# A change to a kernel

A Trainium2 kernel in Tile. Each change is traced through the code before it is run; then its result is given, and at the end why.

## The inputs

From the reference program:

~~~python
D_MODEL = 1024
BATCH = 1
SEQ = 256
DEPTH = 2
CHUNK = 64
MEM_LEN = 256
Q_BLOCK = 128
N_MIXERS = 2
DA_HEADS = 6
DA_HEAD_DIM = 64
DA_WIDTH = DA_HEADS * 2 * DA_HEAD_DIM
HG_HEADS = 6
HG_KEY_DIM = 128
HG_VAL_DIM = 128
HG_KEY_WIDTH = HG_HEADS * HG_KEY_DIM
HG_VAL_WIDTH = HG_HEADS * HG_VAL_DIM
MEM_HEADS = 4
MEM_HEAD_DIM = 64
MEM_WIDTH = MEM_HEADS * MEM_HEAD_DIM
MIX_WIDTH = DA_WIDTH + MEM_WIDTH
D_FF_DENSE = 2816
N_EXPERTS = 8
TOP_K = 2
D_FF_EXPERT = 3584
EPS = 1e-6
MASK_VALUE = -1e30
N_A = (DEPTH + 1) // 2
N_B = DEPTH // 2
F32 = jnp.float32
RET_HEADS = 4
RET_DK = 256
RET_DV = 512
RET_CHUNK = 128
MLA_HEADS = 8
MLA_NOPE = 128
MLA_ROPE = 64
MLA_V = 128
MLA_Q_RANK = 256
MLA_KV_RANK = 256
ATTN_Q_BLOCK = 128
MOBA_HEADS = 16
MOBA_DH = D_MODEL // MOBA_HEADS
MOBA_BLOCK = 256
MOBA_TOPK = 3
MOBA_Q_CHUNK = 32
ROPE_THETA = 10000.0
LN_EPS = 1e-5
RMS_EPS = 1e-6
NEG = -1e30
DN_ALPHA = (2.0 * DEPTH) ** 0.25
DN_BETA = (8.0 * DEPTH) ** -0.25
N_ODD = DEPTH // 2
def setup_inputs(seed=0):
    out = dict(first_inputs(seed))
    for name, value in second_inputs(seed + 1).items():
        if name != "x":
            out[name + "_2"] = value
    for name, value in third_inputs(seed + 2).items():
        if name != "x":
            out[name + "_3"] = value
    return out
def setup_inputs(seed=0):
    import zlib
    import numpy as np
    out = dict(_drawn_inputs(seed))
    spreads = {}
    factors = {'a_mem_norm': 8.0,
     'b_out_norm': 3.324,
     'b_mem_norm': 8.0,
     'q_norm_even_2': 8.0,
     'kv_norm_even_2': 8.0,
     'norm_post_3': 2.958,
     'mlstm_conv_b_3': 2.692}
    for name, (base, spread) in spreads.items():
        noise = np.random.default_rng([zlib.crc32(name.encode()), seed]).standard_normal(out[name].shape)
        drawn = base * np.exp(spread * noise) if base else spread * noise
        out[name] = __import__('jax').numpy.asarray(drawn.astype(out[name].dtype))
    for name, factor in factors.items():
        out[name] = (out[name] * factor).astype(out[name].dtype)
    return out
~~~

## The kernel

This version passes the check below. Parts that the changes do not touch are left out, as marked.

~~~python
import math
from contextlib import ExitStack
import numpy as np
import concourse.bass as bass
import concourse.tile as tile
from concourse import mybir
from concourse._compat import with_exitstack
F32 = mybir.dt.float32
FR = mybir.dt.float32r
BF = mybir.dt.bfloat16
I32 = mybir.dt.int32
U32 = mybir.dt.uint32
# ... lines 13 to 16 left out
MUL, ADD, SUB, MAX, MIN = ALU.mult, ALU.add, ALU.subtract, ALU.max, ALU.min
P = 128
S = 256
D = 1024
# ... lines 21 to 23 left out
def constants():
    i = np.arange(P)
    c = {}
    c["ident"] = f32(np.eye(P))
# ... lines 28 to 64 left out
class Kern:
    def __init__(self, ctx, tc, ins, cst, out):
# ... lines 67 to 69 left out
        self.V, self.A, self.G, self.T = nc.vector, nc.scalar, nc.gpsimd, nc.tensor
        self.n = 0
        mk = lambda name, bufs, **k: ctx.enter_context(tc.tile_pool(name=name, bufs=bufs, **k))
        self.cp = mk("cp", 1)
        self.xp = mk("xp", 1)
        self.wp = mk("wp", 1)
        self.kp = mk("kp", 1)
        self.sm = mk("sm", 4)
        self.tp = mk("tp", 1)
        self.ps = mk("ps", 1, space=bass.MemoryType.PSUM)
# ... lines 80 to 86 stand in the diff
        if not self.spreading:
            self.spreading = True
            for _ in range(min(n, len(self.later))):
                self.later.pop(0)()
            self.spreading = False
    def nm(self, s="t"):
        self.n += 1
        return f"{s}{self.n}"
    def small(self, n, dtype=F32, tag=None):
        return self.sm.tile([P, n], dtype, name=self.nm("s"), tag=tag or f"s{n}", bufs=6)
    def w2(self, shape=(P, 512), dtype=F32, tag="w2", bufs=None):
        return self.tp.tile(list(shape), dtype, name=self.nm("w"), tag=tag, bufs=bufs or self.NW)
    def bank(self, tag, shape=(P, 512), dtype=F32):
        return self.ps.tile(list(shape), dtype, name=self.nm("p"), tag="mm" if tag == "mm" else "q", bufs=4)
    def load(self, dst, src, eng=None):
        (eng or self.nc.sync).dma_start(dst, src)
    def const(self, name, pool=None, shape=None, dtype=F32):
        t = (pool or self.cp).tile(list(shape or self.c[name].shape), dtype, name=self.nm("c"))
        self.load(t, self.c[name])
        return t
    def bcast(self, src, n, pool, eng=None):
        t = pool.tile([P, n], F32, name=self.nm("b"))
        self.load(t, bass.AP(tensor=src.tensor, offset=src.offset, ap=[[0, P], [1, n]]), eng)
        return t
    def setup(self):
        self.ident = self.const("ident")
        self.gains = {}
        self.mem = self.load_mem()
    def load_mem(self):
        mem = self.big("kl", (P, 2, D))
        for m in range(2):
            self.load(mem[:, m], self.i["mem"][0, m * P:(m + 1) * P, :])
        return mem
    def columns(self, specs, pool=None):
# ... lines 121 to 130 left out
        for g in groups:
            tot = g[-1][3] + g[-1][2]
            r = self.w2((P, P))
            for key, ap, n, at in g:
                self.load(r[at:at + n, :], bass.AP(tensor=ap.tensor, offset=ap.offset, ap=[[P, n], [1, P]]))
            pt = self.bank("tp")
            self.T.transpose(pt[:, :tot], r[:tot, :], self.ident[:tot, :tot])
            t = pool.tile([P, tot], F32, name=self.nm("g"))
            self.V.tensor_copy(t, pt[:, :tot])
            for key, ap, n, at in g:
                self.gains[key] = t[:, at:at + n]
    def rsq(self, v, scale=1.0, eps=0.0, mk=None):
        V = self.V
        n = v.shape[1]
        h, y, t = (mk() if mk else self.small(n, tag=f"r{n}") for _ in range(3))
        V.tensor_scalar(y, v, float(scale), float(eps), op0=MUL, op1=ADD)
        V.tensor_scalar(h, y, -0.5, None, op0=MUL)
        V.tensor_scalar(y.bitcast(I32), y.bitcast(I32), 1, None, op0=ALU.arith_shift_right)
# ... lines 149 to 163 left out
    def ktile(self):
        a = self.kp.tile([P, 8, S], FR, name=self.nm("kh"), tag="kh", bufs=self.NK)
        b = self.kp.tile([P, 8, S], FR, name=self.nm("kl"), tag="kl", bufs=self.NK)
        return a, b
    def big(self, which, shape, dtype=F32):
        return self.kp.tile(list(shape), dtype, name=self.nm("big"), tag=which, bufs=self.NK)
    def to_k(self, src, nk, kt, k0=0, gain=None, bias=None, scale=1.0):
        hi, lo = kt
        step = 1 if gain is not None else 2
        for k in range(0, nk, step):
            kk = min(step, nk - k)
            pt = self.bank("tp")
            pv = pt.rearrange("p (k t) -> p k t", t=S)
            for j in range(kk):
                for m in range(2):
                    self.T.transpose(pv[:, j, m * P:(m + 1) * P], src[:, m, (k + j) * P:(k + j + 1) * P], self.ident)
            h, l = hi[:, k0 + k:k0 + k + kk], lo[:, k0 + k:k0 + k + kk]
            if bias is not None:
# ... lines 182 to 188 left out
            elif gain is not None:
# ... lines 190 to 192 left out
            elif scale != 1.0:
                self.A.activation(h, pv[:, :kk], AF.Copy, scale=scale)
                self.V.scalar_tensor_tensor(l, pv[:, :kk], scale, h.bitcast(F32), op0=MUL, op1=SUB)
            else:
                self.A.activation(h, pv[:, :kk], AF.Copy)
                self.V.tensor_tensor(l, pv[:, :kk], h.bitcast(F32), SUB)
    def slot(self):
        pool, n = self.added
        self.turn = (self.turn + 1) % (self.NRAW + n)
# ... lines 202 to 209 stand in the diff
            wi = ap.shape[1]
            self.load(rv[:, :, at:at + wi], ap.rearrange("(k p) c -> p k c", p=P))
            at += wi
# ... lines 213 to 219 stand in the diff
        self.V.tensor_tensor(lo, raw, hi.bitcast(F32), SUB)
        self.spread(self.pace)
        return hi.rearrange("p (k c) -> p k c", k=nk), lo.rearrange("p (k c) -> p k c", k=nk)
    def linear(self, kts, nkt, parts, w, ms=((0, P), (P, P)), bias=None, k_first=0):
        out = [self.bank("mm") for _ in ms]
        step = max(1, min(nkt, 2048 // w))
        if bias is not None:
            for o, (a, n) in zip(out, ms):
                self.T.matmul(o[:n, :w], self.ones2[:, :n], bias, start=True, stop=False)
        for k0 in range(0, nkt, step):
            nk = min(step, nkt - k0)
            wh, wl = self.weights([ap[k0 * P:(k0 + nk) * P, :] for ap in parts], nk, w)
            for o, (a, n) in zip(out, ms):
                for k in range(nk):
                    kh, kl = kts[(k0 + k) // 8]
                    kk = (k0 + k) % 8
                    first, last = k0 + k == 0 and bias is None, k0 + k == nkt - 1
                    self.T.matmul(o[:n, :w], kh[:, kk, a:a + n], wh[:, k], start=first, stop=False)
                    self.T.matmul(o[:n, :w], kh[:, kk, a:a + n], wl[:, k], start=False, stop=False)
                    self.T.matmul(o[:n, :w], kl[:, kk, a:a + n], wh[:, k], start=False, stop=last)
        return out
    def linear_fm(self, kt, ap):
        wh, wl = self.weights([ap], 8, S)
        o = self.bank("mm", (P, 2, S))
        for b in range(2):
            sl = slice(b * P, (b + 1) * P)
            for k in range(8):
                self.T.matmul(o[:, b], wh[:, k, sl], kt[0][:, k], start=(k == 0), stop=False)
                self.T.matmul(o[:, b], wh[:, k, sl], kt[1][:, k], start=False, stop=False)
                self.T.matmul(o[:, b], wl[:, k, sl], kt[0][:, k], start=False, stop=(k == 7))
        return o
    def split_bias(self):
        b = self.w2((120, 124))
        hi = self.w2((120, 124), FR, tag="w1", bufs=2)
        self.load(b, self.i["b_in_3"][0].rearrange("(r c) -> r c", r=120))
        self.V.tensor_copy(hi, b)
        self.V.tensor_tensor(b, b, hi.bitcast(F32), SUB)
        dp = self.ctx.enter_context(self.tc.tile_pool(name="dp", bufs=1, space=bass.MemoryType.DRAM))
        self.brow = dp.tile([2, 14880], F32, name="brow")
        self.load(self.brow[0].rearrange("(r c) -> r c", r=120), hi.bitcast(F32))
        self.load(self.brow[1].rearrange("(r c) -> r c", r=120), b)
    def bias_rows(self, cols):
        r = self.p3.tile([2, 512], FR, name=self.nm("br"), tag="br", bufs=2)
        at = 0
        for c, w in cols:
            self.load(r[:, at:at + w].bitcast(F32), self.brow[:, c:c + w])
            at += w
        return r[:, :at]
    def residual(self, kts, nkt, W):
        for n in range(2):
            o = self.linear(kts, nkt, [W[:, n * 512:(n + 1) * 512]], 512)
            for m in range(2):
                xs = self.x[:, m, n * 512:(n + 1) * 512]
                self.V.tensor_tensor(xs, xs, o[m], ADD)
    def softmax_rows(self, s, G, p, sums):
        nb = self.small(G)
        self.V.tensor_reduce(nb, s, AX.X, MAX, negate=True)
        for g in range(G):
            self.A.activation(p[:, g], s[:, g], AF.Exp, bias=nb[:, g:g + 1], accum_out=sums[:, g:g + 1])
    def causal(self, m, heads, po, dv, sums):
        nk = P * (m + 1)
        G = 512 // nk
        T = self.T
        for h0 in range(0, len(heads), G):
            hs = heads[h0:h0 + G]
            n = len(hs)
            s = self.bank("at", (P, G, nk))
            for j, (qk, _) in enumerate(hs):
                for i, (q, k) in enumerate(qk):
                    T.matmul(s[:, j], q[:, m * P:(m + 1) * P], k[:, :nk], start=(i == 0), stop=False)
                T.matmul(s[:, j, m * P:], self.identb, self.causal_b, start=False, stop=True)
            p = self.w2((P, G, nk))
            self.softmax_rows(s[:, :n], n, p, sums[:, h0:h0 + n])
# ... lines 293 to 296 left out
    def mem_attention(self, kT, v, qT, cat, at):
        for m in range(2):
            o = self.bank("at")
            rr = self.small(4)
            for j in range(2):
                s = self.bank("at", (P, 2, S))
                sl = slice(64 * j, 64 * j + 64)
                for b in range(2):
                    self.T.matmul(s[:, b], qT[sl, b, m * P:(m + 1) * P], kT[sl, b, :], start=True, stop=True)
                p = self.w2((P, 2, S))
                sums = self.small(2)
                self.softmax_rows(s, 2, p, sums)
                self.V.reciprocal(rr[:, j:4:2], sums)
# ... lines 310 to 318 left out
    def transposed(self, blocks, eng=None, bufs=None, tag="w2"):
        pt = self.bank("tp", (P, 4, P))
        for j, b in enumerate(blocks):
            self.T.transpose(pt[:, j], b, self.ident)
# ... lines 323 to 329 left out
    def mem_side(self, pool, gain, W):
        mem = self.mem or self.load_mem()
        self.mem = None
        r = self.rsq(self.sumsq(mem, D), 1.0 / D, 1e-6)
        mk = self.ktile()
        self.to_k(mem, 8, mk, gain=self.gains[gain])
# ... lines 336 to 344 left out
    def fm(self, src, nb, dst, scale=None, offs=None):
        offs = offs or [b * P for b in range(nb)]
        for b0 in range(0, nb, 2):
# ... lines 348 to 350 left out
            for b in range(n):
                for m in range(2):
                    self.T.transpose(pv[:, b, m * P:(m + 1) * P], src[:, m, offs[b0 + b]:offs[b0 + b] + P], self.ident)
            if scale is None:
# ... lines 355 to 357 left out
    def block1_mix_a(self):
        I, V, A, T, tc = self.i, self.V, self.A, self.T, self.tc
        with tc.tile_pool(name=self.nm("pa"), bufs=1) as pool:
            W = I["a_w_in"][0]
            self.added = (pool, 1)
            kT_m, v_m = self.mem_side(pool, "a_mem_norm", I["a_w_mem_kv"][0])
            for m in range(2):
                self.load(self.x[:, m], I["x"][0, m * P:(m + 1) * P, :])
            dist = self.const("dist", pool)
            lv = pool.tile([P, 4, 64], F32, name="lamv")
            for j, n in enumerate(("a_lam_q1", "a_lam_k1", "a_lam_q2", "a_lam_k2")):
                ap = I[n]
                self.load(lv[:, j], bass.AP(tensor=ap.tensor, offset=ap.offset, ap=[[0, P], [1, 64]]))
# ... lines 371 to 380 left out
            xk = self.ktile()
            self.to_k(self.x, 8, xk, gain=self.gains["a_norm_mix"])
            rstd = self.rsq(self.sumsq(self.x, D), 1.0 / D, 1e-6)
            ck = self.ktile()
            rq = self.small(2)
            V.tensor_scalar(rq, rstd, 0.125, None, op0=MUL)
            o = self.linear([xk], 8, [W[:, 2304:2560]], 256)
# ... lines 388 to 395 left out
            for g in range(3):
# ... lines 397 to 400 left out
                for j in range(3):
                    c0 = 768 * j + S * g
                    o = self.linear([xk], 8, [W[:, c0:c0 + S]], S)
                    t = v if j == 2 else qk[j]
                    for m in range(2):
                        A.activation(t[:, m], o[m][:, :S], AF.Copy, scale=(rq if j == 0 else rstd)[:, m:m + 1])
# ... lines 407 to 409 left out
                for m in range(2):
                    nk = P * (m + 1)
                    sb = self.big("kh" if m == 0 else "kl", (P, 2, 2, S))
                    for j in range(2):
                        s = self.bank("at", (P, 2, S))
                        sl = slice(64 * j, 64 * j + 64)
                        for h in range(2):
                            T.matmul(s[:, h, :nk], qT[sl, h, m * P:(m + 1) * P], kT[sl, h, :nk], start=True, stop=True)
                        for h in range(2):
                            slope = 2.0 ** (-8.0 * (2 * g + h + 1) / 6)
                            V.scalar_tensor_tensor(sb[:, h, j, :nk], dist[:, m, :nk], -slope, s[:, h, :nk],
# ... lines 421 to 423 left out
                    nb, sums = self.small(4), self.small(4)
                    for h in range(2):
                        V.tensor_reduce(nb[:, 2 * h:2 * h + 2], sb[:, h, :, :nk], AX.X, MAX, negate=True)
                        for j in range(2):
                            A.activation(sb[:, h, j, :nk], sb[:, h, j, :nk], AF.Exp, bias=nb[:, 2 * h + j:2 * h + j + 1],
                                         accum_out=sums[:, 2 * h + j:2 * h + j + 1])
                    r = self.small(4)
                    V.reciprocal(r, sums)
                    V.tensor_copy(r0, r[:, 0:4:2])
                    aa = self.w2((P, 2, S))
                    for h in range(2):
                        cf = self.small(1)
                        V.scalar_tensor_tensor(cf, sums[:, 2 * h:2 * h + 1], neglam, r[:, 2 * h + 1:2 * h + 2],
                                               op0=MUL, op1=MUL)
                        V.scalar_tensor_tensor(aa[:, h, :nk], sb[:, h, 1, :nk], cf, sb[:, h, 0, :nk], op0=MUL, op1=ADD)
# ... lines 439 to 445 left out
            self.residual([ck], 8, I["a_w_out"][0])
            self.added = (None, 0)
    def head_rms(self, po, H, r0, gain, dst, gate=None):
        V, A = self.V, self.A
# ... lines 450 to 453 left out
        if r0 is not None:
# ... lines 455 to 457 left out
        if r0 is not None:
            V.tensor_tensor(f, f, r0, MUL)
        for h in range(H):
            V.scalar_tensor_tensor(dst[:, h * P:(h + 1) * P], po[:, h * P:(h + 1) * P], f[:, h:h + 1],
                                   gain if gate is None else gate[:, h * P:(h + 1) * P], op0=MUL, op1=MUL)
    def block1_dense(self):
        I, V, A = self.i, self.V, self.A
        W, Wd = I["dense_w_gate_up"][0], I["dense_w_down"][0]
        F = 2816
        xk = self.ktile()
        self.to_k(self.x, 8, xk, gain=self.gains["dense_norm"])
        rstd = self.rsq(self.sumsq(self.x, D), 1.0 / D, 1e-6)
        hk = [self.ktile() for _ in range(3)]
        self.swiglu([xk], W, F, rstd, hk, ((0, P), (P, P)))
        self.residual(hk, F // P, Wd)
    def swiglu(self, kts, W, F, rstd, hk, ms):
        V, A, T = self.V, self.A, self.T
        f = 0
        while f < F:
            w = min(512, F - f)
            nb = w // P
            go = self.linear(kts, 8, [W[:, f:f + w]], w, ms)
            uo = self.linear(kts, 8, [W[:, F + f:F + f + w]], w, ms)
            for m, (a, n) in enumerate(ms):
                sg = self.w2((P, 512))
                sc = 1.0 if rstd is None else rstd[:n, m:m + 1]
                A.activation(sg[:n, :w], go[m][:n, :w], AF.Silu, scale=sc)
                V.scalar_tensor_tensor(sg[:n, :w], uo[m][:n, :w], sc, sg[:n, :w], op0=MUL, op1=MUL)
                pt = self.bank("tp", (P, 4, P))
                for b in range(nb):
                    T.transpose(pt[:, b, :n], sg[:n, b * P:(b + 1) * P], self.ident[:n, :n])
                k0 = f // P
                b = 0
                while b < nb:
                    kt, kk = hk[(k0 + b) // 8], (k0 + b) % 8
                    e = min(nb - b, 8 - kk)
                    h, l = kt[0][:, kk:kk + e, a:a + n], kt[1][:, kk:kk + e, a:a + n]
                    A.activation(h, pt[:, b:b + e, :n], AF.Copy)
                    V.tensor_tensor(l, pt[:, b:b + e, :n], h.bitcast(F32), SUB)
                    b += e
            f += w
    def block1_mix_b(self):
        I, V, A, T, G, tc = self.i, self.V, self.A, self.T, self.G, self.tc
        with tc.tile_pool(name=self.nm("pb"), bufs=1) as pool:
            W = I["b_w_in"][0]
            stage = self.big("kh", (P, 2, 8, P))
            self.load(stage, self.c["levels"])
            levels = self.big("kl", (P, 2, 8, P), FR)
            V.tensor_copy(levels, stage)
            stage = self.big("kh", (P, 7 * 64 + P))
            self.load(stage, self.c["levsel"])
# ... lines 509 to 513 left out
            xk = self.ktile()
            self.to_k(self.x, 8, xk, gain=self.gains["b_norm_mix"])
            rstd = self.rsq(self.sumsq(self.x, D), 1.0 / D, 1e-6)
            rq = self.small(2)
            V.tensor_scalar(rq, rstd, 0.125, None, op0=MUL)
            ck = self.ktile()
            fz = self.big("kh", (P, 2, 768))
            kk = self.big("kl", (P, 2, 768))
            for n in range(2):
                o = self.linear([xk], 8, [W[:, 768 + 384 * n:768 + 384 * (n + 1)]], 384)
                for m in range(2):
                    sl = slice(384 * n, 384 * (n + 1))
                    z, k = fz[:, m, sl], kk[:, m, sl]
                    A.activation(z, o[m][:, :384], AF.Copy, scale=rstd[:, m:m + 1])
                    A.activation(k, z, AF.Abs)
                    A.activation(k, k, AF.Exp, scale=-1.0)
            o = self.linear([xk], 8, [W[:, 3072:3328]], S)
# ... lines 531 to 533 left out
            ln = self.big("kh", (P, 2, 768))
# ... lines 535 to 538 left out
            fh = self.big("kh", (P, 2, 768), FR)
# ... lines 540 to 547 left out
            for g in range(3):
# ... lines 549 to 552 left out
                o = self.linear([xk], 8, [W[:, c0:c0 + S], W[:, 1536 + c0:1536 + c0 + S]], 512)
                for m in range(2):
                    A.activation(q[:, m], o[m][:, :S], AF.Copy, scale=rstd[:, m:m + 1])
                    A.activation(v[:, m], o[m][:, S:], AF.Copy, scale=rstd[:, m:m + 1])
                o = self.linear([xk], 8, [W[:, 2304 + c0:2304 + c0 + S]], S)
                for m in range(2):
                    A.activation(gt[:, m], o[m][:, :S], AF.Copy, scale=rstd[:, m:m + 1])
# ... lines 560 to 570 left out
                for h in range(2):
                    at = pool.tile([P, 3, P], F32, name=self.nm("at"), tag="at", bufs=2)
                    ats.append(at)
                    V.memset(at, 0.0)
                    fs = slice(c0 + h * P, c0 + (h + 1) * P)
                    for half in range(2):
                        e = pool.tile([P, 2, 4, P], F32, name=self.nm("e"), tag="e", bufs=2)
                        for m in range(2):
                            d = self.bank("at", (P, 4, P))
                            for f in (fh, fl):
                                T.matmul(d, f[:, m, fs], levels[:, m, 4 * half:4 * half + 4], start=f is fh, stop=f is fl)
# ... lines 582 to 602 left out
                    for m in range(2):
                        ts = slice(m * P, (m + 1) * P)
# ... lines 605 to 609 left out
                for h, at in enumerate(ats):
                    hs = slice(h * P, (h + 1) * P)
# ... lines 612 to 617 left out
            self.residual([ck], 8, I["b_w_out"][0])
    def moe(self):
        I, V, A, T, G, tc = self.i, self.V, self.A, self.T, self.G, self.tc
        E, F = 8, 3584
        with tc.tile_pool(name=self.nm("pe"), bufs=1) as pool:
# ... lines 623 to 625 left out
            self.load(rt, I["moe_router"][0].rearrange("(k p) e -> p k e", p=P))
            gr = self.big("kl", (P, D))
            self.load(gr, bass.AP(tensor=I["moe_norm"].tensor, offset=I["moe_norm"].offset, ap=[[0, P], [1, D]]))
            gain = self.gains["moe_norm"]
            V.tensor_tensor(rt, rt, gain.unsqueeze(2).to_broadcast([P, 8, E]), MUL)
            lp = [self.bank("mm") for _ in range(2)]
            for k in range(0, 8, 2):
                pt = self.bank("tp", (P, 2, S))
                for j in range(2):
                    for m in range(2):
                        T.transpose(pt[:, j, m * P:(m + 1) * P], self.x[:, m, (k + j) * P:(k + j + 1) * P], self.ident)
# ... lines 637 to 641 left out
            rstd = self.rsq(self.sumsq(self.x, D), 1.0 / D, 1e-6)
            sel = pool.tile([P, 2, E], F32, name="sel")
            cmb = pool.tile([P, 2, E], F32, name="cmb")
            for m in range(2):
                lg, mx, fx = self.small(E), self.small(8), self.small(8)
                ix = self.small(8, U32, tag="ix")
                V.tensor_scalar(lg, lp[m][:, :E], rstd[:, m:m + 1], None, op0=MUL)
# ... lines 649 to 674 left out
            V.tensor_copy(mi, most)
            t = self.big("kh", (P, 2, D))
            th, tl = (pool.tile([P, 2, D], FR, name=self.nm("t")) for _ in range(2))
            for m in range(2):
                V.scalar_tensor_tensor(t[:, m], self.x[:, m], rstd[:, m:m + 1], gr, op0=MUL, op1=MUL)
                A.activation(th[:, m], t[:, m], AF.Copy)
# ... lines 681 to 690 stand in the diff
        V, A, T = self.V, self.A, self.T
        pool, th, tl, sel, cmb, rk, iota = self.moe_state
        def places():
            g = pool.tile([P, 2, 2, P], FR, name=self.nm("g"), tag="g", bufs=2)
            for m in range(2):
                for j in range(2):
                    V.tensor_scalar(g[:, m, j], iota[:, base:base + P], rk[:, m, e + j:e + j + 1], sel[:, m, e + j:e + j + 1],
# ... lines 698 to 708 left out
        def back(j):
            gf = out["g"].bitcast(F32)
            pt = self.bank("tp", (P, 4, P))
            for m in range(2):
                T.transpose(pt[:, m], gf[:, m, j], self.ident)
# ... lines 714 to 722 left out
    def expert_slots(self, base):
        I, V, A, T, G = self.i, self.V, self.A, self.T, self.G
        E, F = 8, 3584
        got = {}
        for f in self.gather(0, base, got):
            f()
        for e in range(E):
            j = e % 2
            if j == 0:
                cur, got = got, {}
            elif e < E - 1:
                self.later += self.gather(e + 1, base, got)
            self.pace = 1
            W, Wd = I["moe_w_gate_up"][0, e], I["moe_w_down"][0, e]
            xk = tuple(t[:, :, j * P:(j + 1) * P] for t in cur["x"])
            gT, w = cur["back", j]
            hk = [self.ktile() for _ in range(2)]
            halves = [(a[:, :, s:s + P], b[:, :, s:s + P]) for a, b in hk for s in (0, P)]
            self.swiglu([xk], W, F, None, halves, ((0, P),))
            for n in range(2):
                o = self.linear(halves, F // P, [Wd[:, n * 512:(n + 1) * 512]], 512, ((0, P),))[0]
                yh, yl = self.w2(dtype=FR), self.w2(dtype=FR)
                A.activation(yh, o, AF.Copy, scale=w)
                V.scalar_tensor_tensor(yl, o, w, yh.bitcast(F32), op0=MUL, op1=SUB)
                def scatter(m, n=n, yh=yh, yl=yl, gT=gT):
                    o = self.bank("tp")
                    T.matmul(o, gT[:, m], yh, start=True, stop=False)
                    T.matmul(o, gT[:, m], yl, start=False, stop=True)
                    xs = self.x[:, m, n * 512:(n + 1) * 512]
                    V.tensor_tensor(xs, xs, o, ADD)
                self.later += [lambda m=m, f=scatter: f(m) for m in range(2)]
            if e == E - 1:
                self.spread(len(self.later))
        self.pace = 0
    def angles(self):
        I, V, A = self.i, self.V, self.A
        self.cos = self.bp.tile([P, 2, 160], F32, name="cos")
        self.sin = self.bp.tile([P, 2, 160], F32, name="sin")
        inv = self.w2((P, 160))
        c = self.c["inv"]
        self.load(inv, bass.AP(tensor=c.tensor, offset=c.offset, ap=[[0, P], [1, 160]]))
        pi = self.small(2, I32, tag="posi")
        self.load(pi, I["positions_2"][0].rearrange("(m p) -> p m", p=P))
# ... lines 766 to 770 left out
        big = 12582912.0
# ... lines 772 to 775 left out
        V.tensor_scalar(k, a, 1.0 / two_pi, big, op0=MUL, op1=ADD)
        V.tensor_scalar(k, k, -big, None, op0=ADD)
# ... lines 778 to 786 left out
        V, G = self.V, self.G
# ... lines 788 to 797 left out
        self.A.activation(dst, o, AF.Copy, scale=scale)
        th = self.w2((P, n))
        self.A.activation(th, dst, AF.Tanh, scale=0.5)
        self.V.scalar_tensor_tensor(dst, th, 1.0, dst, op0=ADD, op1=MUL)
    def block2_even(self):
        I, V, A, T, G, tc = self.i, self.V, self.A, self.T, self.G, self.tc
        W = I["w_in_even_2"][0]
        fn = self.big("kl", (P, D))
        self.load(fn, bass.AP(tensor=I["final_norm"].tensor, offset=I["final_norm"].offset, ap=[[0, P], [1, D]]))
        with tc.tile_pool(name=self.nm("pv"), bufs=1) as pool:
            f4 = lambda *sh: pool.tile([P, *sh], F32, name=self.nm("f"), tag="f4", bufs=6)
            f2 = lambda *sh: pool.tile([P, *sh], F32, name=self.nm("f"), tag="f2", bufs=4)
            xk = self.ktile()
            self.to_k(self.x, 8, xk, gain=self.gains["final_norm"])
            rstd = pool.tile([P, 2], F32, name="rstd")
            V.tensor_copy(rstd, self.rsq(self.sumsq(self.x, D), 1.0 / D, 1e-6))
            for m in range(2):
                V.scalar_tensor_tensor(self.x[:, m], self.x[:, m], rstd[:, m:m + 1], fn, op0=MUL, op1=MUL)
            lat = f4(2, 512)
            o = self.linear([xk], 8, [W[:, 6144:6656]], 512)
            for m in range(2):
                A.activation(lat[:, m], o[m], AF.Copy, scale=rstd[:, m:m + 1])
            mg = self.big("kh", (P, 2, D))
# ... lines 821 to 823 left out
            for w in (384, 352, 352):
                o = self.linear([xk], 8, [W[:, at:at + w]], w)
                for m in range(2):
                    c = 64 if at == 6656 else 0
                    if c:
                        A.activation(kpe[:, m, 64:], o[m][:, :64], AF.Copy, scale=rstd[:, m:m + 1])
                    g0 = at + c - 6720
                    self.gate(o[m][:, c:w], mg[:, m, g0:g0 + w - c], rstd[:, m:m + 1])
# ... lines 832 to 841 left out
            self.to_k(lat, 2, lk, 0, gain=self.gains["q_norm"])
            self.to_k(lat[:, :, S:], 2, lk, 2, gain=self.gains["kv_norm"])
# ... lines 844 to 852 left out
            for hf in range(2):
# ... lines 854 to 859 left out
                kv = self.big("kl", (P, 2, D))
# ... lines 861 to 876 left out
                for m in range(2):
# ... lines 878 to 880 left out
                    sums, r = self.small(4), self.small(4)
                    self.causal(m, heads, po, P, sums)
                    V.reciprocal(r, sums)
                    V.tensor_scalar(r, r, 0.5, None, op0=MUL)
                    for h in range(4):
                        hs = slice(h * P, (h + 1) * P)
# ... lines 887 to 890 left out
            self.load(dec, self.c["decay"])
            rk = self.small(2, tag="rk")
            V.tensor_scalar(rk, rstd, 1.0 / 16, None, op0=MUL)
            ckr = [self.ktile() for _ in range(2)]
            for h in range(4):
                qk, v, gt = f4(2, 2, S), f4(2, 512), f4(2, 512)
                o = self.linear([xk], 8, [W[:, S * h:S * (h + 1)], W[:, 1024 + S * h:1024 + S * (h + 1)]], 512)
                for m in range(2):
                    A.activation(qk[:, m, 0], o[m][:, :S], AF.Copy, scale=rstd[:, m:m + 1])
# ... lines 900 to 911 left out
                o = self.linear([xk], 8, [W[:, 2048 + 512 * h:2048 + 512 * (h + 1)]], 512)
                for m in range(2):
                    A.activation(v[:, m], o[m], AF.Copy, scale=rstd[:, m:m + 1])
                o = self.linear([xk], 8, [W[:, 4096 + 512 * h:4096 + 512 * (h + 1)]], 512)
                for m in range(2):
                    self.gate(o[m], gt[:, m], rstd[:, m:m + 1])
# ... lines 918 to 926 left out
                for m in range(2):
# ... lines 928 to 935 left out
                    V.bn_aggr(mv, st)
                    f = self.rsq(mv[:, 1:2], 1.0, 1e-5)
                    nb = self.small(1)
                    V.tensor_scalar(f, f, 0.5, None, op0=MUL)
                    V.scalar_tensor_tensor(nb, mv[:, 0:1], -1.0, f, op0=MUL, op1=MUL)
                    A.activation(cat[:, m], po, AF.Identity, scale=f, bias=nb)
# ... lines 942 to 948 stand in the diff
            o = self.linear(kts, nkt, [W[:, n * 512:(n + 1) * 512]], 512)
            for m in range(2):
                xs = self.x[:, m, n * 512:(n + 1) * 512]
                self.V.scalar_tensor_tensor(xs, xs, alpha, o[m], op0=MUL, op1=ADD)
    def post_norm(self, i, split=True):
        I, V = self.i, self.V
        gb = self.big("kl", (P, 2, D))
        for j, n in enumerate(("ln_g_2", "ln_b_2")):
            ap = I[n][i]
            self.load(gb[:, j], bass.AP(tensor=ap.tensor, offset=ap.offset, ap=[[0, P], [1, D]]))
        for m in range(2):
            xm = self.x[:, m]
            st, mv = self.small(12), self.small(2)
            for j in range(2):
                V.bn_stats(st[:, 6 * j:6 * j + 6], xm[:, 512 * j:512 * (j + 1)])
            V.bn_aggr(mv, st)
            f = self.rsq(mv[:, 1:2], 1.0, 1e-5)
            V.scalar_tensor_tensor(xm, xm, mv[:, 0:1], gb[:, 0], op0=SUB, op1=MUL)
            V.scalar_tensor_tensor(xm, xm, f, gb[:, 1], op0=MUL, op1=ADD)
        if split:
            xk = self.ktile()
            self.to_k(self.x, 8, xk)
            return xk
    def block2_odd(self, xk):
        I, V, A, T, G, tc = self.i, self.V, self.A, self.T, self.G, self.tc
        W = I["w_in_odd_2"][0]
        with tc.tile_pool(name=self.nm("po"), bufs=1) as pool:
# ... lines 976 to 982 left out
            for g in range(2):
                rot = []
                for j in range(2):
                    t, r = f4(2, 512), f4(2, 512)
                    c0 = 1024 * j + 512 * g
                    o = self.linear([xk], 8, [W[:, c0:c0 + 512]], 512)
# ... lines 989 to 997 left out
                for b0 in range(0, 4, 2):
                    pt = self.bank("tp", (P, 2, S))
                    for b in range(2):
                        for m in range(2):
                            T.transpose(pt[:, b, m * P:(m + 1) * P], rot[0][:, m, (b0 + b) * P:(b0 + b + 1) * P], self.ident)
# ... lines 1003 to 1006 left out
                o = self.linear([xk], 8, [W[:, c0:c0 + 512]], 512)
                for m in range(2):
                    A.activation(v[:, m], o[m], AF.Copy)
                o = self.linear([xk], 8, [W[:, c0 + 1024:c0 + 1536]], 512)
# ... lines 1011 to 1013 left out
                for m in range(2):
# ... lines 1015 to 1017 left out
                    sums, r = self.small(8), self.small(8)
                    self.causal(m, heads, po, 64, sums)
                    V.reciprocal(r, sums)
                    V.tensor_scalar(r, r, 0.5, None, op0=MUL)
                    V.tensor_tensor(cat[:, m].rearrange("p (h e) -> p h e", h=8), po.rearrange("p (h e) -> p h e", h=8),
                                    r.unsqueeze(2).to_broadcast([P, 8, 64]), MUL)
# ... lines 1024 to 1030 stand in the diff
        self.V.tensor_copy(self.identb, self.ident)
        cz = self.w2((P, P))
        self.load(cz, self.c["causal"])
        self.causal_b = self.cp.tile([P, P], BF, name="causalb")
        self.V.tensor_copy(self.causal_b, cz)
        self.ones2 = self.cp.tile([2, P], FR, name="ones2")
        self.V.memset(self.ones2.bitcast(F32), 1.0)
        b = I["b_in_3"][0]
        W = I["mlstm_conv_w_3"][0]
        dw = I["conf_dw_w_3"][0]
        specs = [(n, I[n], 8) for n in ("b_norm_mix", "b_mem_norm", "dense_norm", "moe_norm", "final_norm")]
        specs += [("q_norm", I["q_norm_even_2"], 2), ("kv_norm", I["kv_norm_even_2"], 2),
                  ("c", I["c_3"], 8), ("b_ada", I["b_ada_3"], 24), ("norm_pre", I["norm_pre_3"], 8),
                  ("norm_post", I["norm_post_3"], 8), ("pe", I["nsa_cmp_pe_3"], 64),
                  ("b_a", b[0:2048], 16), ("b_b", b[5128:8200], 24), ("b_c", b[8200:9736], 12),
                  ("b_cks", b[9736:9992], 2), ("b_ckw", b[10248:10504], 2), ("cw_b", I["mlstm_conv_b_3"], 16),
                  ("cw", W, 64), ("dw_b", I["conf_dw_b_3"], 8), ("cln_g", I["conf_ln_g_3"], 8),
                  ("cln_b", I["conf_ln_b_3"], 8), ("dw0", dw[0:16], 128), ("dw1", dw[16:31], 120)]
# ... lines 1049 to 1062 stand in the diff
            A.activation(r[:1], o[:1], AF.Copy)
# ... lines 1064 to 1072 stand in the diff
        bias = self.bias_rows(cols)
        return self.linear([self.hk], 8, [I["w_in_3"][0][:, a:a + n] for a, n in cols], sum(n for _, n in cols), bias=bias)
    def branch(self, i, yk, mk=None):
        I, V, A, G = self.i, self.V, self.A, self.G
        for n in range(2):
            sl = slice(n * 512, (n + 1) * 512)
            o = self.tm(11808 + 1024 * i + 512 * n, 512)
# ... lines 1080 to 1082 left out
            o = self.linear([yk], 8, [I["w_branch_3"][0, i][:, sl]], 512)
            for m in range(2):
                if i == 0:
                    V.scalar_tensor_tensor(self.merged[:, m, sl], th[m], 1.0, o[m], op0=ADD, op1=MUL)
                else:
                    V.scalar_tensor_tensor(th[m], th[m], 1.0, o[m], op0=ADD, op1=MUL)
                    (V if mk else G).tensor_tensor(self.merged[:, m, sl], self.merged[:, m, sl], th[m], ADD)
            if mk:
# ... lines 1091 to 1096 stand in the diff
            A.activation(xn[:, m], self.x[:, m], AF.Square, accum_out=ss)
            rstd = self.rsq(ss, 1.0 / D, 1e-6)
# ... lines 1099 to 1104 stand in the diff
            yk = self.mlstm()
            self.merged = self.big("kl", (P, 2, D))
            self.branch(0, yk)
            state = self.nsa_in()
            self.pace = 0
            self.spread(len(self.later))
            yk2 = self.nsa(*state)
            self.pace = 1
            yk = self.conformer_out(u)
            self.pace = 2
            self.branch(1, yk)
            self.pace = 0
            self.spread(len(self.later))
            gnp = self.big("kh", (P, D))
            for n in range(2):
                b = self.w2((P, 4, P))
                A.activation(b, self.ada[:, 16 + 4 * n:20 + 4 * n].unsqueeze(2).to_broadcast([P, 4, P]), AF.Copy)
                pt = self.bank("tp", (P, 4, P))
                for j in range(4):
                    T.transpose(pt[:, j], b[:, j], self.ident)
# ... lines 1125 to 1135 left out
            for m in range(2):
                s1 = self.small(1)
                V.tensor_tensor(s1, ss[:, 2 * m:2 * m + 1], ss[:, 2 * m + 1:2 * m + 2], ADD)
                f = self.rsq(s1, 1.0 / D, 1e-6)
                t = self.big("kl", (P, D))
                for n in range(2):
                    sl = slice(n * 512, (n + 1) * 512)
                    V.scalar_tensor_tensor(t[:, sl], outs[n][m], f, gnp[:, sl], op0=MUL, op1=MUL)
                    V.tensor_tensor(t[:, sl], t[:, sl], self.x[:, m, sl], ADD)
                    self.load(self.out[0, m * P:(m + 1) * P, sl], t[:, sl])
    def mlstm(self):
        I, V, A, T, G, pool = self.i, self.V, self.A, self.T, self.G, self.p3
# ... lines 1148 to 1150 left out
        self.load(tri, self.c["tri"])
# ... lines 1152 to 1157 left out
        cw, cb = self.gains["cw"], self.gains["cw_b"]
        self.mlstm_weights(self.tm(5120, 8), tri, wt, em)
        for h in range(4):
# ... lines 1161 to 1163 left out
            self.load(nq, bass.AP(tensor=ap.tensor, offset=ap.offset, ap=[[0, P], [1, S]]))
# ... lines 1165 to 1177 left out
            for j in range(2):
                o = self.linear_fm(self.hk, I["w_in_3"][0][:, 1024 * j + S * h:1024 * j + S * (h + 1)])
                for b in range(2):
                    kb = 8 * j + 2 * h + b
                    A.activation(ci[:, 2 * j + b, 3:], o[:, b], AF.Identity, bias=self.gains["b_a"][:, kb:kb + 1])
# ... lines 1183 to 1192 left out
            for m in range(2):
                nk = P * (m + 1)
                s = self.bank("at")
                for b in range(2):
                    T.matmul(s[:, :nk], u[:, b, m * P:(m + 1) * P], u[:, 2 + b, :nk], start=(b == 0), stop=(b == 1))
# ... lines 1198 to 1223 left out
        V, A, T, pool = self.V, self.A, self.T, self.p3
# ... lines 1225 to 1229 left out
        A.activation(t, t, AF.Exp, scale=-1.0)
        A.activation(t, t, AF.Ln, bias=1.0)
        V.scalar_tensor_tensor(lf, lf, 0.0, t, op0=MIN, op1=SUB)
# ... lines 1233 to 1260 left out
        A.activation(em, em, AF.Exp, scale=-1.0)
# ... lines 1262 to 1265 left out
    def conformer_in(self):
        I, V, A, G, pool = self.i, self.V, self.A, self.G, self.p3
        W = I["w_in_3"][0]
# ... lines 1269 to 1293 left out
    def conformer_out(self, u):
        I, V, A, T = self.i, self.V, self.A, self.T
        W = I["w_in_3"][0]
# ... lines 1297 to 1332 left out
    def nsa_in(self):
        I, V, A, T, G, pool = self.i, self.V, self.A, self.T, self.G, self.p3
        W = I["w_in_3"][0]
# ... lines 1336 to 1390 left out
        qT = self.big("kh", (P, 8, S))
        for g in range(4):
            o = self.linear_fm(self.hk, W[:, 8200 + S * g:8200 + S * (g + 1)])
# ... lines 1394 to 1397 left out
        for c0, n in ((9736, "b_cks"), (10248, "b_ckw")):
            o = self.linear_fm(self.hk, W[:, c0:c0 + S])
            k = f2(2, S)
            for g in range(2):
                A.activation(k[:, g], o[:, g], AF.Identity, bias=self.gains[n][:, g:g + 1])
# ... lines 1403 to 1413 left out
    def nsa(self, kcmp, vcmp, qT, ks, v, ga):
        I, V, A, T, G, pool = self.i, self.V, self.A, self.T, self.G, self.p3
# ... lines 1416 to 1418 left out
        self.load(cmask, self.c["cmask"])
        yk = []
        def compressed(g, m, hc):
# ... lines 1422 to 1428 left out
            nb, sums, r = self.small(4), self.small(4), self.small(4)
# ... lines 1430 to 1433 left out
            V.tensor_reduce(sums, p, AX.X, ADD)
            V.tensor_scalar(r, sums, 1e-30, None, op0=MAX)
# ... lines 1436 to 1438 left out
            for h in range(4):
                T.transpose(pt[:16, h], p[:, h], self.ident)
# ... lines 1441 to 1447 left out
        def full(g, m, hc, w):
# ... lines 1449 to 1452 left out
            sums, r = self.small(4), self.small(4)
            self.causal(m, heads, po, P, sums)
            V.reciprocal(r, sums)
            V.tensor_tensor(r, r, gsl[:, :, 1 + w], MUL)
            for h in range(4):
                hs = slice(h * P, (h + 1) * P)
# ... lines 1459 to 1465 left out
        for g in range(2):
# ... lines 1467 to 1474 left out
            self.later.append(first)
            for m in range(2):
                self.later.append(lambda g=g, m=m, at=at: compressed(g, m, at["hc"]))
                for w in range(2):
                    self.later.append(lambda g=g, m=m, w=w, at=at: full(g, m, at["hc"], w))
            self.later.append(lambda g=g, at=at: gated(g, at["hc"], at["z"]))
        return yk
    def start(self):
        I = self.i
        self.columns([("a_mem_norm", I["a_mem_norm"], 8), ("a_norm_mix", I["a_norm_mix"], 8)])
    def finish(self):
        self.load(self.out[0].rearrange("(m p) d -> p m d", p=P), self.x)
    def run(self, phases=None):
        do = lambda p: phases is None or p in phases
        tc = self.tc
        self.start()
        with tc.tile_pool(name="bp", bufs=1) as self.bp:
            if do("a"):
                self.block1_mix_a()
            else:
                for m in range(2):
                    self.load(self.x[:, m], self.i["x"][0, m * P:(m + 1) * P, :])
            self.early()
            if do("d"):
                self.block1_dense()
            if do("b"):
                self.block1_mix_b()
# ... lines 1502 to 1509 stand in the diff
                if xk is None:
                    xk = self.ktile()
                    self.to_k(self.x, 8, xk)
                self.block2_odd(xk)
            if do("3"):
                self.block3()
        if not do("3"):
            self.finish()
_INS = ['x', 'mem', 'a_norm_mix', 'a_w_in', 'a_lam_q1', 'a_lam_k1', 'a_lam_q2', 'a_lam_k2', 'a_subln', 'a_mem_norm',
        'a_w_mem_kv', 'a_w_out', 'b_norm_mix', 'b_w_in', 'b_lb_logits', 'b_out_norm', 'b_mem_norm', 'b_w_mem_kv',
        'b_w_out', 'dense_norm', 'dense_w_gate_up', 'dense_w_down', 'moe_norm', 'moe_router', 'moe_w_gate_up',
        'moe_w_down', 'final_norm', 'positions_2', 'w_in_even_2', 'q_norm_even_2', 'w_uq_even_2',
        'kv_norm_even_2', 'w_ukv_even_2', 'w_out_even_2', 'w_in_odd_2', 'w_out_odd_2', 'ln_g_2', 'ln_b_2', 'c_3',
        'w_ada_3', 'b_ada_3', 'norm_pre_3', 'norm_post_3', 'w_in_3', 'b_in_3', 'mlstm_conv_w_3', 'mlstm_conv_b_3',
# ... lines 1524 to 1528 left out
def kernel(**inputs):
# ... lines 1530 to 1538 left out
    out = nc.dram_tensor("out_0_dram", (1, S, D), F32, kind="ExternalOutput").ap()
# ... lines 1540 to 1543 left out
~~~

## The check

Each version is built for the chip and then run in the instruction-level simulator with its race detector on. The run must end, and the outputs must be finite and agree with the reference within bounds. A version can fail by a data race, a semaphore race, a deadlock, NaN or inf, wrong values, a read of memory that it has not written, or a refusal by the build. The simulator fills memory that was never written with NaN and refuses most reads of bytes that still belong to an earlier tile. Tile gives a tile its slot at its first write; tiles of one tag take their slots in the order in which the code first writes them, while other ready work may be reordered; a deadlock over slots is found when the kernel is built.

## Change 1, to the kernel above

~~~diff
--- before.py
+++ after.py
@@ -80,7 +80,7 @@
         self.NRAW, self.NHI, self.NLO, self.NK, self.NW = 3, 3, 3, 4, 5
         self.XM = 1
         self.x = self.xp.tile([P, 2, D], F32, name="x")
-        self.added, self.turn = (None, 0), 0
+        self.added, self.turn, self.ahead = (None, 0), 0, []
         self.later, self.pace, self.spreading = [], 0, False
         self.setup()
     def spread(self, n):
@@ -202,8 +202,8 @@
         if self.turn < n:
             return pool.tile([P, 2048], F32, name=self.nm("raw"), tag="raw", bufs=n)
         return self.wp.tile([P, 2048], F32, name=self.nm("raw"), tag="raw", bufs=self.NRAW)
-    def plain(self, parts, nk, w):
-        raw = self.slot()
+    def plain(self, parts, nk, w, slot=None):
+        raw = slot if slot is not None else self.slot()
         rv = raw[:, :nk * w].rearrange("p (k c) -> p k c", k=nk)
         at = 0
         for ap in parts:
@@ -213,7 +213,7 @@
         return raw
     def weights(self, parts, nk, w):
         n = nk * w
-        raw = self.plain(parts, nk, w)[:, :n]
+        raw = (self.ahead.pop(0) if self.ahead else self.plain(parts, nk, w))[:, :n]
         hi = self.wp.tile([P, 2048], FR, name=self.nm("whi"), tag="whi", bufs=self.NHI)[:, :n]
         lo = self.wp.tile([P, 2048], FR, name=self.nm("wlo"), tag="wlo", bufs=self.NLO)[:, :n]
         self.A.activation(hi, raw, AF.Copy)
@@ -681,10 +681,14 @@
                 V.tensor_tensor(tl[:, m], t[:, m], th[:, m].bitcast(F32), SUB)
             self.moe_state = (pool, th, tl, sel, cmb, rk, iota)
             self.added = (pool, self.XM)
-            self.adaptive()
+            self.adaptive((0, 1, 2), lambda: None)
+            W = I["moe_w_gate_up"][0, 0]
+            self.ahead = [self.plain([W[k * P:(k + 4) * P, c:c + 512]], 4, 512) for c, k in ((0, 0), (0, 4), (F, 0))]
             n = self.nc.values_load(mi[0:1, 0:1], min_val=0, max_val=S)
+            kept, self.ahead = self.ahead, []
             with tc.If(n > P):
                 self.expert_slots(P)
+            self.ahead = kept
             self.expert_slots(0)
             self.added = (None, 0)
     def gather(self, e, base, out):
@@ -942,7 +946,9 @@
                     G.tensor_tensor(cat[:, m], cat[:, m], gt[:, m], MUL)
                 self.to_k(cat, 4, ckr[h // 2], 4 * (h % 2))
             self.deep_residual([ckr[0], ckr[1], ckc], 24, I["w_out_even_2"][0])
-        return self.post_norm(0)
+        xk = self.post_norm(0)
+        self.adaptive((3,), lambda: self.big("kh", (P, 2048)))
+        return xk
     def deep_residual(self, kts, nkt, W):
         alpha = 4.0 ** 0.25
         for n in range(2):
@@ -1024,7 +1030,7 @@
                     G.tensor_tensor(cat[:, m], cat[:, m], gt[:, m], MUL)
                 self.to_k(cat, 4, ck, 4 * g)
             self.deep_residual([ck], 8, I["w_out_odd_2"][0])
-        return self.post_norm(1, split=False)
+        self.post_norm(1, split=False)
     def early(self):
         I = self.i
         self.identb = self.cp.tile([P, P], BF, name="identb")
@@ -1049,14 +1055,15 @@
         self.columns(specs, self.bp)
         self.angles()
         self.split_bias()
-    def adaptive(self):
+    def adaptive(self, ns, slot):
         I, V, A, T = self.i, self.V, self.A, self.T
         c = self.gains["c"]
-        self.ada = self.bp.tile([P, 24], F32, name="ada")
-        for n in range(6):
+        if 0 in ns:
+            self.ada = self.bp.tile([P, 24], F32, name="ada")
+        for n in ns:
             o = self.bank("mm")
             for k0 in (0, 4):
-                w = self.plain([I["w_ada_3"][0][k0 * P:(k0 + 4) * P, n * 512:(n + 1) * 512]], 4, 512)
+                w = self.plain([I["w_ada_3"][0][k0 * P:(k0 + 4) * P, n * 512:(n + 1) * 512]], 4, 512, slot())
                 for k in range(4):
                     T.matmul(o[:1], c[:, k0 + k:k0 + k + 1], w[:, k * 512:(k + 1) * 512], start=(k0 + k == 0), stop=(k0 + k == 7))
             r = self.w2()
@@ -1064,9 +1071,13 @@
             pt = self.bank("tp")
             for j in range(4):
                 T.transpose(pt[:, j:j + 1], r[:1, j * P:(j + 1) * P], self.ident[:1, :1])
-            V.tensor_tensor(self.ada[:, 4 * n:4 * n + 4], pt[:, :4], self.gains["b_ada"][:, 4 * n:4 * n + 4], ADD)
-        V.scalar_tensor_tensor(self.ada[:, 8:16], self.ada[:, 8:16], 1.0, self.gains["norm_pre"], op0=ADD, op1=MUL)
-        V.tensor_tensor(self.ada[:, 16:24], self.ada[:, 16:24], self.gains["norm_post"], MUL)
+            sl = slice(4 * n, 4 * n + 4)
+            ad = self.ada[:, sl]
+            V.tensor_tensor(ad, pt[:, :4], self.gains["b_ada"][:, sl], ADD)
+            if n in (2, 3):
+                V.scalar_tensor_tensor(ad, ad, 1.0, self.gains["norm_pre"][:, 4 * n - 8:4 * n - 4], op0=ADD, op1=MUL)
+            elif n > 3:
+                V.tensor_tensor(ad, ad, self.gains["norm_post"][:, 4 * n - 16:4 * n - 12], MUL)
     def tm(self, c0, w, more=()):
         I = self.i
         cols = [(c0, w), *more]
@@ -1091,6 +1102,8 @@
                 self.to_k(self.merged[:, :, sl], 4, mk, 4 * n, scale=0.5)
     def block3(self):
         I, V, A, T, tc = self.i, self.V, self.A, self.T, self.tc
+        if not self.even:
+            self.adaptive((3,), lambda: None)
         xn = self.big("kh", (P, 2, D))
         for m in range(2):
             ss = self.small(1)
@@ -1099,6 +1112,8 @@
             A.activation(xn[:, m], self.x[:, m], AF.Copy, scale=rstd)
         self.hk = self.ktile()
         self.to_k(xn, 8, self.hk, gain=self.ada[:, 8:16], bias=self.ada[:, 0:8])
+        alt = ["kl", "kh"] * 2
+        self.adaptive((4, 5), lambda: self.big(alt.pop(), (P, 2048)))
         with tc.tile_pool(name=self.nm("p3"), bufs=1) as self.p3:
             u = self.conformer_in()
             self.pace = 6
@@ -1502,8 +1517,9 @@
             if do("m"):
                 self.moe()
             elif do("3"):
-                self.adaptive()
+                self.adaptive((0, 1, 2), lambda: None)
             xk = None
+            self.even = do("e")
             if do("e"):
                 xk = self.block2_even()
             if do("o"):
~~~

### Trace

1. The hunks in order.
   - `__init__`: adds `self.ahead`, an empty list.
   - `plain`: takes an optional `slot`, a [P, 2048] F32 tile.
   - `weights`: takes `self.ahead.pop(0)` in place of a fresh raw tile when the list is not empty.
   - `moe`: `adaptive` now covers n = 0..2. Three raw tiles (tag `raw`) are loaded before `values_load` and `tc.If`, hidden during the If, and restored for `expert_slots(0)`.
   - `block2_even`: `adaptive((3,), ...)` through tag `kh`, after `post_norm(0)`.
   - `block2_odd`: drops a return value.
   - `adaptive`: loops over `ns`; gain arithmetic goes per 4-column piece of `ada`.
   - `block3`: a fallback for n = 3, then n = 4, 5 through tags `kh`/`kl`.
   - `run`: sets `self.even` and changes the `adaptive` call.

2. Do the prefetched tiles hold what their consumers expect? `expert_slots(0)` starts with e = 0 and `swiglu([xk], W, F, ...)`. The first call is `linear(kts, 8, [W[:, 0:512]], 512)`, where `step = max(1, min(8, 2048 // 512))` = 4. The weights calls are therefore rows 0:512, then rows 512:1024, of columns 0:512. The third call is rows 0:512 of columns F:F+512 with F = 3584. The prefetch list is `((0, 0), (0, 4), (F, 0))`, each as `W[k * P:(k + 4) * P, c:c + 512]`, so all three match in order and shape. In the fourth call the list is empty, and rows 512:1024 of the up half are loaded normally. The contents are right.

3. Where do the three tiles live? `moe` sets `self.added = (pool, self.XM)` with XM = 1, and NRAW = 3. `slot` steps `self.turn = (self.turn + 1) % (3 + 1)`. Turn 0 gives the `raw` tile of the `pe` pool with bufs=1; turns 1, 2 and 3 give `raw` of `wp` with bufs=3. So there are four raw slots in all. `adaptive((0, 1, 2), lambda: None)` passes None, so its six loads go through `slot` too and are finished with by its matmuls. Its tiles free up without help from later code.

4. The turn on entry depends on the total of earlier calls, but only two cases exist for three consecutive turns out of four. Either the prefetch takes turns 1, 2, 3, leaving only the `pe` slot free, or it takes turn 0 and two of the others, leaving one `wp` slot free. In each case the DMAs in `plain` are the first writes, so all three slots are taken before the If in the order of the code.

5. When are they freed? The only readers are `self.A.activation(hi, raw, AF.Copy)` and `self.V.tensor_tensor(lo, raw, hi.bitcast(F32), SUB)` in `weights`, reached by `self.ahead.pop(0)`. The line `kept, self.ahead = self.ahead, []` empties the list before `with tc.If(n > P):`, and `self.ahead = kept` comes after the body. So no reader is inside the If; all are in `expert_slots(0)`, after it.

6. What does the If body need? Its `expert_slots(P)` also runs `swiglu` and the down projection for 8 experts, and each `weights` call there goes to `plain` and `slot`.
   - Case one (1, 2, 3 held): the first call is turn 0, the free `pe` slot. The second is turn 1, a fourth `wp` raw tile while all three `wp` slots are held.
   - Case two, for example 2, 3, 0 held: the first call is turn 1, the last `wp` slot. The next are turns 2 and 3, which can reuse that slot once its split is done. The one after is turn 0, needing the single `pe` slot, which a prefetched tile holds.
   - Holding 0, 1, 2 or 3, 0, 1 ends likewise, at the next turn 0.

   Every case meets a blocked first write within the first four raw tiles of the body, out of dozens it asks for: `swiglu` alone makes 7 × 2 × 2 = 28 per expert.

7. Can the blocked load be satisfied by reordering? It waits for a prefetched tile's release, which waits for the activation and subtract in `expert_slots(0)`. Instructions of an If are scheduled as one unit and cannot be interleaved with those outside, so the later readers cannot be pulled into the body. Could they be hoisted ahead of the whole If? Their `hi` and `lo` tiles are first written after those of the body, under tags `whi` and `wlo` with bufs=3, and same-tag first writes keep the order of the code. Thus the body's `whi` tiles must come before them, and the body's own raw load stands before those. The cycle is closed: raw load in the If, release of a prefetched tile, split in `expert_slots(0)`, body of the If.

8. Does the runtime value of n help, since the body may be skipped when no expert has more than 128 rows? The body is traced and given slots whatever n becomes, so the slot cycle exists when the kernel is built.

9. The remaining places, briefly. In `adaptive`, n = 2 uses `norm_pre[:, 0:4]` and n = 3 uses `[:, 4:8]`; n = 4 and 5 use `norm_post[:, 0:4]` and `[:, 4:8]`, the same columns as the former 8:16 and 16:24 operations. `ada` is created in the n = 0 call, in `bp`, which stays open through `block3`. Columns 8:16 are complete before `to_k(xn, ...)`: n = 2 in `moe`, n = 3 after the even mixer or in the fallback.

10. `alt` holds four names and is popped four times (two n, two k0): kh, kl, kh, kl. In `block3` the tags hold `xn` and `hk` on `kh` and `hk` on `kl`, out of NK = 4 each, so two more on each fit. A [P, 2048] F32 tile is 8 KiB per partition, the same as a ktile half of 8 × 256. After `post_norm(0)` the returned `xk` holds one `kh`, and two staging tiles fit. The operands are F32 SBUF and PSUM on Vector and Tensor, as the Trainium skill's PSUM page allows: one PSUM input in the bias add, none in the gain operations.

11. The dropped return in `block2_odd` carried None and `run` ignores it.

12. Weighing: data, gain slices and staging tags all close. The slot cycle of steps 4 to 7 does not; it follows for every starting turn and does not depend on timing or input. The forecast is a deadlock over the `raw` slots, found while the kernel is built, before any value can be computed.

Verdict before the run: it deadlocks (chance of passing: 4 in 100).

### Result

The version deadlocked.

~~~text
DeadlockException: Deadlock detected!
Tile raw888_4973 (needed by I-4884, BassTileConditionalBlock from kernel.py::689) is waiting for a slot of tag 'raw' of pool 'wp' (bufs=3); only 2 of that tag's slots are held (by raw861_4864, raw863_4868), but this control-flow block can't start until as many are free as its body uses.
If the tiles on a line above must be live at the same time, raise bufs= for their tag or give some of them another tag.
  line 1556, in kernel: with tile.TileContext(nc) as tc:
~~~

## Trying a fix

Steps 4 to 7 found it. The message is their case 3, 0, 1: `raw861_4864` and `raw863_4868` hold two of `wp`'s three `raw` slots, while conditional block I-4884 needs all three for `raw888_4973`. Prefetch and body need disjoint slots; keeping the body in `pe` costs no space.

~~~diff
--- before.py
+++ after.py
@@ -684,10 +684,12 @@
             self.adaptive((0, 1, 2), lambda: None)
             W = I["moe_w_gate_up"][0, 0]
+            self.turn = self.XM - 1
             self.ahead = [self.plain([W[k * P:(k + 4) * P, c:c + 512]], 4, 512) for c, k in ((0, 0), (0, 4), (F, 0))]
             n = self.nc.values_load(mi[0:1, 0:1], min_val=0, max_val=S)
             kept, self.ahead = self.ahead, []
+            nraw, self.NRAW = self.NRAW, 0
             with tc.If(n > P):
                 self.expert_slots(P)
-            self.ahead = kept
+            self.ahead, self.NRAW = kept, nraw
             self.expert_slots(0)
             self.added = (None, 0)
~~~

Starting from turn 0, the prefetch takes turns 1, 2 and 3, all of `wp`'s slots. With `NRAW` at 0 the body computes (turn + 1) % 1 = 0 and asks only for the `pe` slot, whose tile is released after each split. After the If, `NRAW` is 3 again, and a later `wp` load waits only for an earlier split. SBUF totals stay the same. The remaining risks are a left-out use of `NRAW` and a hidden fault in the later `kh`/`kl` staging. Chance of passing: 86 in 100.

The patched version passed the check.

The pass confirms that the build no longer deadlocks and that the outputs agree in the check; the patched version was not run on a chip. The patch cures the fault and keeps all three early loads. It gives up overlap in the If body, where each raw load now waits for the split of the one before it in the single `pe` slot. No run tested forcing the turn apart from `NRAW` = 0.

## Why change 1 failed

The deciding rule comes from the message: a control-flow block cannot start until as many slots of a tag are free as its body uses. Before the change the same If stood before the same `expert_slots(0)`, but each raw tile written ahead of it, those of `adaptive()` included, had its readers ahead of it too, so no raw slot stayed held across the block.

On a chip. The build stops while the instructions are being ordered, so no program exists and nothing reaches a chip.

The trace in hindsight. The forecast was right. Steps 5 and 7 decided it: no reader inside the If, and the block is one unit.

Step 6 is false in its words "Every case meets a blocked first write within the first four raw tiles of the body": by the message the block itself cannot start, since it wants three `wp` slots free at once and only one is. Its reasoning "turns 2 and 3, which can reuse that slot" fails for the same reason.

The other counts hold on recounting: six loads in `adaptive`, 28 raw tiles per expert in `swiglu` alone, four pops of `alt`. The result bears out step 8: the deadlock is found at the build, whatever n is. The patched version keeps the prefetch contents of step 2 and the `ada` slices and `kh`/`kl` staging of steps 9 and 10, and it passed with them.

To carry over. When tiles are loaded ahead of a conditional block and read only after it, count, for each tag of each pool, the slots that stay held against all the slots of it that the body uses, because the block starts only when that many are free at once.
